# A change to a kernel

A Trainium2 kernel in raw Bass. Each change is traced through the code before it is run; then its result is given, and at the end why.

## The inputs

From the reference program:

~~~python
D_MODEL = 1024
BATCH = 1
SEQ = 256
DEPTH = 2
HEAD_DIM = 64
ROPE_THETA = 10000.0
A_Q_HEADS = 8
A_KV_HEADS = 2
A_WINDOW = 128
A_BLOCK = 128
B_Q_HEADS = 8
B_Q_RANK = 256
B_IDX_HEADS = 8
B_IDX_DIM = HEAD_DIM
B_TOPK_MAX = 256
B_QBLOCK = 128
C_HEADS = 16
C_BLOCK = 256
C_TOPK = 3
C_QCHUNK = 16
D_FF = 4 * D_MODEL
N_EVEN = (DEPTH + 1) // 2
N_ODD = DEPTH // 2
DN_ALPHA = (2 * DEPTH) ** 0.25
DN_BETA = (8 * DEPTH) ** -0.25
LN_EPS = 1e-5
RMS_EPS = 1e-6
AB_WIDTHS = (A_Q_HEADS * HEAD_DIM, A_KV_HEADS * HEAD_DIM, A_KV_HEADS * HEAD_DIM,
             B_Q_RANK, HEAD_DIM, HEAD_DIM, B_IDX_DIM, B_IDX_HEADS)
AB_IN_WIDTH = sum(AB_WIDTHS)
AB_MIX_WIDTH = (A_Q_HEADS + B_Q_HEADS) * HEAD_DIM
C_WIDTH = C_HEADS * HEAD_DIM
GRID_W = 64
NUM_MIXERS = 2
MIX_WIDTH = D_MODEL
A_HEADS = MIX_WIDTH // HEAD_DIM
A_WIN_ROWS = 8
A_WIN_COLS = 16
B_Q_HEADS_2 = MIX_WIDTH // HEAD_DIM
B_KV_HEADS = 4
B_QBLK = 128
ROPE_SECTION = HEAD_DIM // 2
PLE_DIM = 256
NORM_EPS = 1e-6
def setup_inputs(seed=0):
    out = dict(first_inputs(seed))
    for name, value in second_inputs(seed + 1).items():
        if name != "x":
            out[name + "_2"] = value
    return out
def setup_inputs(seed=0):
    import zlib
    import numpy as np
    out = dict(_drawn_inputs(seed))
    spreads = {}
    factors = {'ab_q_norm': 8.0,
     'ab_sinks': 8.0,
     'norm_g_2': 3.835,
     'a_rpb_2': 6.535,
     'b_q_norm_2': 8.0,
     'b_k_norm_2': 8.0,
     'ple_norm_g_2': 4.694}
    for name, (base, spread) in spreads.items():
        noise = np.random.default_rng([zlib.crc32(name.encode()), seed]).standard_normal(out[name].shape)
        drawn = base * np.exp(spread * noise) if base else spread * noise
        out[name] = __import__('jax').numpy.asarray(drawn.astype(out[name].dtype))
    for name, factor in factors.items():
        out[name] = (out[name] * factor).astype(out[name].dtype)
    return out
~~~

## The kernel

This version passes the check below. Parts that the changes do not touch are left out, as marked.

~~~python
from contextlib import ExitStack
import numpy as np
import concourse.bass as bass
from concourse import mybir
F32 = mybir.dt.float32
F32R = mybir.dt.float32r
BF16 = mybir.dt.bfloat16
I32 = mybir.dt.int32
U32 = mybir.dt.uint32
ALU = mybir.AluOpType
ACT = mybir.ActivationFunctionType
AX = mybir.AxisListType.X
P = 128
S = 256
T = S // P
D = 1024
KD = D // P
HD = 64
FF = 4 * D
N_SUB = 4
# ... lines 21 to 23 left out
SCALE = HD ** -0.5
MASKED = -1e30
PICKED = -3e38
GRID = 64
# ... lines 28 to 30 left out
C2 = float(np.float32(np.round((TWO_PI - C1) * 2 ** 20) / 2 ** 20))
C3 = float(np.float32(TWO_PI - C1 - C2))
# ... lines 33 to 44 stand in the diff
N_CONST = _at
N_KEPT = CONST["causal"][0]
VEC_A = {"ada_b": 0, "c": 96}
N_VEC_A = 104
VEC_B = {"ln_g": 0, "ln_b": 32, "norm_g": 64, "ple_g": 80, "q_norm": 96}
N_VEC_B = 98
def constants():
    out = np.zeros((P, N_CONST), np.float32)
    def put(name, value):
        a, b = CONST[name]
        out[:, a:b] = value
    row = np.arange(P)[:, None]
# ... lines 57 to 62 stand in the diff
    put("invf", np.concatenate([inv, inv])[None, :])
    put("sign", np.concatenate([-np.ones(HD // 2), np.ones(HD // 2)])[None, :])
# ... lines 65 to 72 left out
    key = np.arange(GRID)[None, :]
    put("near", np.where((key >= start) & (key < start + 16), 0.0, -MASKED))
# ... lines 75 to 81 stand in the diff
    pair = [0]
    updated = {}
    summed = {}
    def tick(name, n=1):
        count[name] += n
        return count[name]
    def rows():
        return tick("rows")
    def add(kind, **k):
        plan.append({"kind": kind, **k})
        return plan[-1]
    def banks(pairs=None):
        if pairs is None:
            b = 2 * (pair[0] % 2)
            pair[0] += 1
            pairs = (b, b + 1)
        got = [(b, uses[b]) for b in pairs]
# ... lines 99 to 111 stand in the diff
        return add(kind, banks=banks(pairs), job=tick("job"), **k)
    def linear(w, c0, width, kc, lhs, end, between=None):
        return linears([(w, c0, width, kc, lhs, end)], between)[0]
    def opened(w, c0, width, kc, lhs, end, pairs=None):
        held = []
        step = min(4, kc)
        v = w.rearrange("(k p) n -> p k n", p=P)
        def emit(h):
            if h == 0:
                held.extend(banks(pairs))
            n = tile(v[:, h * step:(h + 1) * step, c0:c0 + width], step, width, "split")
            last = h == kc // step - 1
            it = add("tokens", tile=n, kc=step, width=width, lhs=lhs, off=h * step, banks=held, first=h == 0, last=last,
                     cut=cuts[lhs][h], enter=h == 0, half=tick("half"))
            if last:
                it["end"] = end
            return it
        return emit
    def evicted(*items):
        return [(b, used + 1) for it in items for b, used in it["banks"]]
    def linears(ofs, between=None):
# ... lines 133 to 136 left out
        for h in range(2 if ofs[0][3] > 4 else 1):
            for bk, (w, c0, width, kc, lhs, end) in zip(own, ofs):
                step = min(4, kc)
                v = w.rearrange("(k p) n -> p k n", p=P)
                n = tile(v[:, h * step:(h + 1) * step, c0:c0 + width], step, width, "split")
                last = h == kc // step - 1
                it = add("tokens", tile=n, kc=step, width=width, lhs=lhs, off=h * step, banks=bk,
                         first=h == 0, last=last, cut=(cuts if len(ofs) > 1 else known)[lhs][h], enter=h == 0, half=tick("half"))
                if between:
                    between()
                    between = None
                    pair[0] = pair_after
                if last:
# ... lines 150 to 156 stand in the diff
            nb = (n + 1) // 2
            if turned:
                it = turned[half]
# ... lines 160 to 166 stand in the diff
            it["banks"] = it["banks"][:nb]
            if nb == 1:
                uses[it["banks"][0][0] + 1] -= 1
            it["after"] = after or []
            it["high"] = tick("high")
            place = it["banks"][0][0] % 4
            it["emptied"] = cut_of.get(place, 0)
# ... lines 174 to 185 stand in the diff
        got = []
        for i in range(0, len(cols), 2):
            got.append(turn(cols[i:i + 2], (slot + i, slot + i + 1), after, wait, bank=4 + i // 2 % 4, engine=("act", "dve")[i // 2 % 2]))
        return got
    def attention(spec):
# ... lines 191 to 193 left out
        def scores(p, turned, pairs=(2, 3)):
            mode, two = spec[2 * p][0], [i[1:] for i in spec[2 * p:2 * p + 2]]
            held[p] = add("scores", mode=mode, heads=two, g=g0 + p, p=p, banks=banks(pairs), after=evicted(*turned))
        def probs(p):
            add("probs", mode=held[p]["mode"], g=g0 + p, p=p, scores=held[p]["banks"], banks=banks((4, 5)))
        def values(p, after=()):
            return add("values", mode=held[p]["mode"], heads=held[p]["heads"], g=g0 + p, p=p, banks=banks((6,)), after=evicted(*after),
                       turned=evicted(next(i for i in plan if i["kind"] == "probs" and i["g"] == g0 + p)))
# ... lines 202 to 226 stand in the diff
        yb = {n: banks((4 + 2 * n, 5 + 2 * n)) for n in range(2)}
        hid_cut = {}
        enter = {0: True, 1: True}
        need = cuts["ht"]
        def up(g, ada=()):
            for j in range(2):
                bk = banks()
                for h in range(2):
                    c0 = g * 1024 + j * 512 + h * 256
                    n = tile(w1[:, :, c0:c0 + 256], KD, 256, "split")
                    it = add("hidden", tile=n, half=h, banks=bk, cut=need, buf=g % 2, c0=4 * j)
                    if 2 * j + h in ada:
                        ada_tiles(1)
                it["end"] = "hidden"
                it["high"] = tick("high")
                it["emptied"] = cut_of.get(bk[0][0], 0)
                tick("cut", 2)
                cut_of[bk[0][0]] = count["cut"]
            hid_cut[g] = count["cut"]
        def down(g, ada=()):
            for n in range(2):
                for h in range(2):
                    k0 = g * 8 + h * 4
                    t = tile(w2[:, k0:k0 + 4, n * 512:(n + 1) * 512], 4, 512, "split")
                    it = add("tokens", tile=t, kc=4, width=512, lhs=("hid", g % 2), off=h * 4, banks=yb[n],
                             first=g == 0 and h == 0, last=g == 3 and h == 1, cut=hid_cut[g], enter=g == 0 and h == 0, half=tick("half"))
                    if 2 * n + h in ada:
                        ada_tiles(1)
                if g == 3:
                    it["end"] = ("y_ln", n, 2 * layer + 1)
# ... lines 257 to 272 stand in the diff
        return it["rows"]
    def turned_rows(wait, s):
        split_rows("xhat", KD, "ht", wait, ("affine", s))
        next(i for i in plan if i["kind"] == "ln" and i["s"] == s - 1)["cut"] = count["cut"]
    def norm_rms(i):
        add("rms", ssq=count["ssq"], i=i)
    def x_rows(gain, half):
# ... lines 280 to 336 stand in the diff
    r = norm_ln(1)
    turned_rows(r, 2)
# ... lines 339 to 341 left out
    scores, probs, values = attention([("causal", h // 2, h % 2, 8 + h // 2, 2048 + HD * h, h) for h in range(16)])
    turned = {}
# ... lines 344 to 346 left out
    def turn_pair(p, items, wait):
        turned[p] = turn([P * p, D + P * p], (p, 8 + p), evicted(*items), wait)
    pair[0] = 0
# ... lines 350 to 361 stand in the diff
    q[1](0)
    scores(0, [turned[0]])
# ... lines 364 to 376 left out
    o_last = values(3)
# ... lines 378 to 389 left out
    y[1](0)
    o_last = values(7)
# ... lines 392 to 397 stand in the diff
    last_rows = norm_ln(3)
    def stream_rows():
        add("resid", s=3)
        tick("ssq", 4)
    def out_rows(i, steps, col):
        w = R[("a" if i == 0 else "b") + "_w_out_2"][0]
        y = [opened(w, n * 512, 512, KD, "ht", ("y_rms", n), (2 * n, 2 * n + 1)) for n in range(2)]
        def split(half):
# ... lines 406 to 431 left out
    scores, probs, values = attention([("near", h // 2, h % 2, 8 + h // 2, 2048 + HD * h, h) for h in range(16)])
    pair[0] = 0
# ... lines 434 to 483 left out
    pair[0] = 0
    kv, q0 = linears([(w, c0, 512, KD, "ht", ("tok", c0, (2, 0), 512)) for c0 in (1024, 0)], second_half)
    add("qk_rope", what=[(1024, 4, 2560)], gain="k", shared=0, rows=rows(), after=evicted(kv))
    key_rows = count["rows"]
# ... lines 488 to 491 left out
    scores, probs, values = attention([("full", h // 2, h % 2, 8 + h // 4, 1280 + HD * (h // 4), h) for h in range(16)])
    q1(0)
    q1 = q1(1)
    key_turned = [turn([2560 + P * (j + i) for i in range(2)], (8 + j, 9 + j), evicted(kv), key_rows, bank=6 + j // 2) for j in (0, 2)]
    def turn_two(p):
        first = p < 4
        turned[p] = turned[p + 1] = turn([P * p, P * (p + 1)], (p, p + 1), evicted(q0 if first else q1), q0_rows if first else q1_rows,
                                         shared=1 if first else 2)
# ... lines 500 to 515 left out
    def after_full(y, split):
# ... lines 517 to 521 left out
        y[1](0)
        values(7)
# ... lines 524 to 539 stand in the diff
    for i, t in enumerate(tiles):
        t["turn"] = i
    held, filled = [None] * RAW_SLOTS, [0] * RAW_SLOTS
    for t in order:
        slot = min(range(RAW_SLOTS), key=lambda i: (held[i]["turn"] if held[i] else -1, i))
# ... lines 545 to 554 stand in the diff
            return ctx.enter_context(nc.sbuf_tensor(name, shape, dt))
        def sem(name):
            return ctx.enter_context(nc.semaphore(name))
# ... lines 558 to 563 left out
        tok = sb("tok", [P, T, 4 * D])
        qkt = sb("qkt", [P, 16, S])
# ... lines 566 to 568 left out
        full = sb("full", [P, 4, 512])
        probs = sb("probs", [P, 2, 2, T, S])
# ... lines 571 to 575 left out
        vec = sb("vec", [P, N_VEC_A + N_VEC_B])
        cs = sb("cs", [P, 3, KD])
        mod = sb("mod", [P, N_SUB, 3 * KD])
# ... lines 579 to 586 left out
        ssq = sb("ssq", [P, T, 2])
# ... lines 588 to 593 left out
        sums = sb("sums", [P, PAIRS_HELD, T, 2])
# ... lines 595 to 600 left out
        def over(owner, offset, name, shape, dt=F32):
            return nc.alloc_sbuf_tensor_at(name, shape, dt, offset=nc.lookup_mloc(owner).addr + offset)
        w_lo = over(raw, 0, "w_lo", [P, RAW_SLOTS, TILE], F32R)
        hid_hi = over(tok, 0, "hid_hi", [P, 2, KD, S], F32R)
        hid_lo = over(tok, 2 * KD * S * 4, "hid_lo", [P, 2, KD, S], F32R)
# ... lines 606 to 611 stand in the diff
        rpb_rows = over(qkt, 12 * D, "rpb_rows", [16, 7, 128])
        rpb_in_rows = over(probs_t, 0, "rpb_in_rows", [16, 7, 31])
# ... lines 614 to 623 left out
        bank = [ctx.enter_context(nc.psum_tensor(f"bank{b}", [P, 512], F32)) for b in range(8)]
        raw_in = [sem(f"raw_in{i}") for i in range(RAW_SLOTS)]
        const_in = sem("const_in")
# ... lines 627 to 632 stand in the diff
        pad_out = sem("pad_out")
        bias_in = [sem(f"bias_in{i}") for i in range(2)]
        final_in = sem("final_in")
        out_done = sem("out_done")
        high_done = sem("high_done")
# ... lines 638 to 644 stand in the diff
        split_done = sem("split_done")
        scaled = sem("scaled")
        pool_rows = sem("pool_rows")
        rows_ready = sem("rows_ready")
        silu_ready = sem("silu_ready")
# ... lines 650 to 670 left out
        def const(name):
            a, b = CONST[name]
            return consts[:, a:b] if b <= N_KEPT else early_consts[:, a - N_KEPT:b - N_KEPT]
        ident = const("ident")
        sources = {"x": x, "xhat": u, "o": u}
        def raw_tile(t):
            return raw[:, t["slot"], 0:t["kc"] * t["cols"]]
# ... lines 678 to 683 left out
        def source(it, t, c):
            if it["src"] == "cq":
                return tok[:, t, 768 + c * P:768 + (c + 1) * P]
# ... lines 687 to 692 stand in the diff
            else:
                engine.wait_ge(tile_done, it["tile"] + 1)
# ... lines 695 to 718 left out
        def _(sp):
# ... lines 720 to 724 left out
            sp.dma_start(vec_rows[0:32, 1, :], ln_rows[0]).then_inc(vec_in, 16)
            sp.dma_start(vec_rows[32:64, 1, :], ln_rows[1]).then_inc(vec_in, 16)
            for name, a, n in (("norm_g_2", 64, 16), ("ple_norm_g_2", 80, 16), ("ab_q_norm", 96, 2)):
                sp.dma_start(vec_rows[a:a + n, 1, :], R[name].rearrange("l (j p) -> (l j) p", p=P)).then_inc(vec_in, 16)
            with nc.allow_non_contiguous_dma("256 positions"):
                sp.dma_start(pos_i[:, :], R["positions"][0].rearrange("(t p) -> p t", p=P)).then_inc(const_in, 16)
            sp.dma_start(early_consts[:, :], R["consts"][:, N_KEPT:N_CONST]).then_inc(const_in, 16)
            for r, t in enumerate(order):
                if r == 4:
                    sp.dma_start(x[:, :, :], R["x"][0].rearrange("(t p) d -> p t d", p=P)).then_inc(x_in, 16)
                old = t["old"]
# ... lines 736 to 743 stand in the diff
                sp.wait_ge(rows_ready, plan[-1]["rows"] - T + t + 1)
                sp.dma_start(out[0, t * P:(t + 1) * P, :], u[:, t, :]).then_inc(out_done, 16)
            sp.wait_ge(out_done, 16 * T)
        @block.gpsimd
        def _(pool):
            norms = [i for i in plan if i["kind"] == "ln"]
            tables = [i["rows"] for i in plan if i["kind"] == "bias_table"]
            def bias_rows():
                nc.gpsimd.memset(rpb_rows[:, :, :], 0.0).then_inc(pool_step, 1)
                pool.dma_start(rpb_in_rows[:, :, :], R["a_rpb_2"][0, :, 4:11, :]).then_inc(rpb_in, 16)
# ... lines 754 to 761 left out
                for i, part in enumerate((1, 0)):
                    if i:
                        pool.wait_ge(rows_ready, tables[0])
                    for half in range(2):
# ... lines 766 to 768 left out
                        ).then_inc(bias_in[part], 16)
            pool.dma_start(sinks[:, 0, :], R["ab_sinks"][0].partition_broadcast(P)).then_inc(misc_in, 16)
            pool.dma_start(gain[:, 0, :], R["b_q_norm_2"][0].partition_broadcast(P)).then_inc(misc_in, 16)
            pool.dma_start(gain[:, 1, :], R["b_k_norm_2"][0].partition_broadcast(P)).then_inc(misc_in, 16)
            for s in range(N_SUB):
                if s:
# ... lines 775 to 780 stand in the diff
                for t in range(0 if s < 3 else 1, T):
                    pool.wait_ge(rows_ready, norms[s]["rows"] - T + t + 1)
                    if "cut" in norms[s]:
                        pool.wait_ge(split_done, norms[s]["cut"])
# ... lines 785 to 788 left out
            for i in range(2):
                pool.wait_ge(probs_turned, p_after[i])
                pool.dma_start(p_rows[:, :, :], R["p_2"][i, 0].rearrange("(t p) d -> p t d", p=P)).then_inc(p_in[i], 16)
# ... lines 792 to 804 left out
        def _(act):
# ... lines 806 to 811 left out
            def split_high(until):
                for n in range(highs[0], min(until + 1, len(split))):
                    high_part(n)
                highs[0] = max(highs[0], until + 1)
            def high_part(n):
# ... lines 817 to 820 left out
                nc.scalar.activation(split_parts(n)[0], raw_tile(t), ACT.Copy).then_inc(high_done, 1)
            def squares(t, n):
                nc.scalar.activation(junk[:, :], x[:, t, n * 512:(n + 1) * 512], ACT.Square,
                                     accum_out=ssq[:, t, n:n + 1]).then_inc(ssq_ready, 1)
# ... lines 825 to 828 left out
            nc.scalar.activation(cs[:, 1, :], vec[:, VEC_A["c"]:VEC_A["c"] + KD], ACT.Tanh, scale=0.5).then_inc(tanh_ready, 1)
            act.wait_ge(angle_ready, 1)
            nc.scalar.activation(sinr[:, :, :], angle[:, 1, :, :], ACT.Sin).then_inc(sin_ready, 1)
            nc.scalar.activation(cosr[:, :, :], angle[:, 2, :, :], ACT.Sin).then_inc(sin_ready, 1)
            split_high(1)
            for it in plan:
                kind = it["kind"]
                if kind == "turn_split":
                    b, used = it["banks"][0]
                    act.wait_ge(job_done, it["job"])
                    if it["emptied"]:
                        act.wait_ge(split_done, it["emptied"])
                    m = min(2, it["n"])
                    hi = parts(it)[0][:, it["a"]:it["a"] + m, :]
                    if it["affine"] and it["affine"][0] == "affine":
                        act.wait_ge(affine_ready, it["affine"][1] + 1)
                    for c in range(m):
                        dst, ps = full[:, b % 4, c * S:(c + 1) * S], bank[b][:, c * S:(c + 1) * S]
# ... lines 847 to 849 left out
                        elif it["affine"][0] == "affine":
                            ins = nc.scalar.activation(dst, ps, ACT.Identity, scale=aff[:, it["affine"][1], 0, k:k + 1],
                                                       bias=aff[:, it["affine"][1], 1, k:k + 1])
                        else:
                            v = N_VEC_A + it["affine"][1] + k
                            ins = nc.scalar.activation(dst, ps, ACT.Copy, scale=vec[:, v:v + 1])
                    ins.then_inc(bank_free[b], 1)
# ... lines 857 to 862 stand in the diff
                    act.wait_ge(job_done, it["job"])
                    nc.scalar.activation(qkt[:, a:z + 1:z - a, :], bank[b][:, :].rearrange("p (c s) -> p c s", c=2), ACT.Copy)\
                        .then_inc(bank_free[b], 1)
                elif kind in ("tokens", "hidden"):
                    n = it["tile"]
                    split_high(it["ahead"])
                    end = it.get("end")
# ... lines 870 to 946 left out
        def _(pe):
            def enter(banks):
                for b, used in banks:
                    if used:
                        pe.wait_ge(bank_free[b], used)
            for it in plan:
                kind = it["kind"]
                if kind == "turn_vectors":
                    pe.wait_ge(const_in, 48)
                    pe.wait_ge(vec_in, 16 * 7)
                    b, _ = it["banks"][0]
# ... lines 958 to 981 stand in the diff
                    if it["src"] == "x":
                        pe.wait_ge(x_in, 16)
                    if it["wait"] and it["src"] != "xhat":
                        pe.wait_ge(rows_ready, it["wait"])
                    if "updated" in it:
                        how, value = it["updated"]
                        if how == "x":
                            pe.wait_ge(x_ready, value)
# ... lines 990 to 1036 left out
                            nc.tensor.matmul(dst, a_hi[:, c, rows], lo[:, k, :], start=it["first"] and k == 0, stop=False)
# ... lines 1038 to 1114 left out
        def _(dve):
# ... lines 1116 to 1168 left out
                        if n == len(it["what"]) - 1 and t == tiles[-1]:
# ... lines 1170 to 1192 left out
            for j, turn in ((1, 0.0), (2, 0.25)):
# ... lines 1194 to 1204 left out
                    ins.then_inc(angle_ready, 1)
                else:
# ... lines 1207 to 1234 stand in the diff
                elif kind == "first_low":
                    split_low(0)
                elif kind == "rope_tables":
                    dve.wait_ge(sin_ready, 2)
                    for t in range(T):
                        link(nc.vector.tensor_tensor(sinr[:, t, :], sinr[:, t, :], const("sign"), ALU.mult))
                    dve.wait_ge(misc_in, 48)
                    link(nc.vector.tensor_scalar(sinks[:, 1, :], sinks[:, 0, :], -1.0, None, ALU.mult))
                elif kind == "gate_row":
# ... lines 1244 to 1250 stand in the diff
                        for i, first in enumerate((KD * it["s"], 32 + KD * it["s"])):
                            ins = nc.vector.tensor_tensor(aff[:, N_SUB, i, :], vec[:, N_VEC_A + first:N_VEC_A + first + KD], ng, ALU.mult)
# ... lines 1253 to 1255 left out
                        dve.wait_ge(affine_ready, N_SUB + 1)
                elif kind == "turn_split":
                    dve.wait_ge(job_done, it["job"])
# ... lines 1259 to 1269 left out
                                ins = nc.vector.tensor_scalar(dst, ps, aff[:, it["affine"][1], 0, k:k + 1], aff[:, it["affine"][1], 1, k:k + 1],
                                                              ALU.mult, ALU.add)
# ... lines 1272 to 1424 left out
                    nc.vector.tensor_tensor(dst, const("near").unsqueeze(1).broadcast_to([P, 48, GRID]), near_rev[:, :, ::-1], ALU.subtract)\
# ... lines 1426 to 1519 left out
def kernel(**inputs):
# ... lines 1521 to 1523 left out
    arrays, rows = {}, {}
    for name in _INS:
        a = np.ascontiguousarray(inputs[name])
        arrays[f"in_{name}"] = a
        rows[name] = nc.dram_tensor(f"in_{name}", a.shape, mybir.dt.from_np(a.dtype), kind="ExternalInput").ap()
    arrays["in_consts"] = constants()
    rows["consts"] = nc.dram_tensor("in_consts", (P, N_CONST), F32, kind="ExternalInput").ap()
# ... lines 1531 to 1535 left out
~~~

## The check

Each version is built for the chip and then run in the instruction-level simulator with its race detector on. The run must end, and the outputs must be finite and agree with the reference within bounds. A version can fail by a data race, a semaphore race, a deadlock, NaN or inf, wrong values, a read of memory that it has not written, or a refusal by the build. The simulator fills memory that was never written with NaN and refuses most reads of bytes that still belong to an earlier tile.

## Change 1, to the kernel above

~~~diff
--- before.py
+++ after.py
@@ -33,12 +33,15 @@
 ROUND = 1.5 * 2 ** 23
 RSQRT_MAGIC = float(0x5F3759DF)
 TILE = 2048
+ADA_ORDER = ((0, 0), (0, 1), (0, 2), (1, 0), (1, 1), (1, 2), (2, 0), (2, 1), (3, 0), (3, 1), (2, 2), (3, 2))
+LATE = {(3, 0), (3, 1)}
+BY_MATMUL = {(0, 0), (0, 1), (0, 2), (1, 0), (1, 2), (2, 2), (3, 2)}
 RAW_SLOTS = 5
 PAIRS_HELD = 3
 HIGH_SLOTS = 3
 CONST = {}
 _at = 0
-for _name, _n in (("ident", P), ("ones", 1), ("axcos", T * HD), ("axsin", T * HD), ("near", GRID),
+for _name, _n in (("ident", P), ("ones", 1), ("sel", 2), ("axcos", T * HD), ("axsin", T * HD), ("near", GRID),
                   ("causal", P), ("window", P), ("invf", HD), ("sign", HD)):
     CONST[_name] = (_at, _at + _n)
     _at += _n
@@ -57,6 +60,7 @@
     col = np.arange(P)[None, :]
     put("ident", np.eye(P))
     put("ones", 1.0)
+    put("sel", np.stack([np.isin(np.arange(P), (32 * c, 64 + 32 * c)) for c in range(2)], 1))
     put("causal", np.where(col <= row, 0.0, -MASKED))
     put("window", np.where(col > row, 0.0, -MASKED))
     inv = 10000.0 ** (-np.arange(0, HD, 2) / HD)
@@ -75,7 +79,7 @@
     return out
 def make_plan(R):
     plan, tiles = [], []
-    count = {"split": 0, "ada": 0, "job": 0, "rows": 0, "cut": 0, "pair": 0, "index": 0, "gated": 0, "ssq": 0, "high": 0, "x": 0, "half": 0}
+    count = {"split": 0, "ada": 0, "sums": 0, "product": 0, "job": 0, "rows": 0, "cut": 0, "pair": 0, "index": 0, "gated": 0, "ssq": 0, "high": 0, "x": 0, "half": 0}
     cuts = {}
     uses = [0] * 8
     cut_of = {}
@@ -99,13 +103,7 @@
         for b in pairs:
             uses[b] += 1
         return got
-    ride = [0, 1, 0, None]
     def tile(view, kc, cols, kind):
-        if kind == "split" and ride[0]:
-            ride[2] += 1
-            if ride[2] % ride[1] == 0:
-                ride[0] -= 1
-                ada_tiles(1, ride[3])
         tiles.append({"view": view, "kc": kc, "cols": cols, "kind": kind, "n": tick(kind) - 1})
         return tiles[-1]["n"]
     def job(kind, pairs=None, **k):
@@ -150,7 +148,7 @@
                     it["end"] = end
                     ends.append(it)
         return ends
-    def split_rows(src, chunks, dst, wait, affine=None, halves=(0, 1), turned=None, after=None):
+    def split_rows(src, chunks, dst, wait, affine=None, halves=(0, 1), turned=None, after=None, pairs=None):
         for half in halves:
             a = 4 * half
             n = min(4, chunks - a)
@@ -160,7 +158,7 @@
                 plan.append(it)
                 it["kind"] = "turn_split"
             else:
-                it = job("turn_split", None if chunks <= 4 else (4 + 2 * half, 5 + 2 * half), src=src, a=a, n=n, dst=dst,
+                it = job("turn_split", pairs if chunks <= 4 else (4 + 2 * half, 5 + 2 * half), src=src, a=a, n=n, dst=dst,
                          wait=wait, affine=affine)
             if src == "x" and updated:
                 it["updated"] = updated[half]
@@ -174,12 +172,11 @@
             tick("cut", nb)
             cut_of[place] = count["cut"]
             cuts[dst] = (count["cut"] if a == 0 else cuts[dst][0], count["cut"])
-    def gate(s):
-        columns(s, (2,))
-        return gate_row(s)
-    def gate_row(s):
-        b, used = next(i for i in plan if i["kind"] == "columns" and i["s"] == s and i["parts"] == (2,))["banks"][0]
-        return job("gate_row", s=s, columns=(b, used + 1))
+    def gate_row(s, pairs=None):
+        how, value = ada_end[s, 2]
+        it = job("gate_row", pairs, s=s, how=how, after=value)
+        summed[2] = it["job"]
+        return it
     def turn(cols, slots, after, wait=0, shared=0, bank=7, engine="act"):
         return add("turn", cols=cols, slots=slots, after=after, wait=wait, shared=shared, engine=engine, banks=banks((bank,)), job=tick("job"))
     def turn_all(cols, slot, after, wait):
@@ -202,25 +199,36 @@
         return scores, probs, values
     def gated(half, col):
         return add("gated", half=half, col=col + half * 512, n=tick("gated", T))
+    ada_end, ada_bank = {}, {}
     def ada_tiles(n, bank=None):
         first = count["ada"]
+        tick("ada", n)
         for i in range(first, first + n):
-            s, part, k = i // 12, i // 4 % 3, i % 4
+            (s, part), k = ADA_ORDER[i // 4], i % 4
             w = R["ada_w"][s // 2, s % 2].rearrange("(k p) n -> p k n", p=P)
-            tile(w[:, 2 * k:2 * k + 2, part * D:(part + 1) * D], 2, D, "ada")
-            add("ada", n=i, s=s, part=part, k=2 * k, after=summed.get(part) if k == 0 else None)
-    def columns(s, parts, bank=None):
-        assert count["ada"] >= 12 * s + 4 * (parts[-1] + 1)
-        bk = banks(None if bank is None else (bank,))
+            view = w[:, 2 * k:2 * k + 2, part * D:(part + 1) * D]
+            if (s, part) in BY_MATMUL:
+                tile(view, 2, D, "product")
+                if k == 0:
+                    ada_bank[s, part] = banks((bank,))[0]
+                it = add("ada_product", n=tiles[-1]["n"], s=s, part=part, k=2 * k, banks=[ada_bank[s, part]])
+                if k == 3:
+                    end = add("ada_rows", s=s, part=part, banks=[ada_bank[s, part]], products=it["n"] + 1, after=summed.get(part))
+                    ada_end[s, part] = ("rows", evicted(end))
+            else:
+                tile(view, 2, D, "sums")
+                it = add("ada_sum", n=tiles[-1]["n"], s=s, part=part, k=2 * k, after=summed.get(part) if k == 0 and (s, part) not in LATE else None)
+                if k == 3:
+                    ada_end[s, part] = ("sums", 2 * (it["n"] + 1))
+    def columns(s, part, pairs=None):
+        how, value = ada_end[s, part]
+        bk = banks(pairs)
         for b, _ in bk[1:]:
             uses[b] -= 1
-        it = add("columns", s=s, parts=parts, banks=bk[:1], job=tick("job"))
-        for part in parts:
-            summed[part] = it["job"]
-        if 1 in parts:
+        it = add("columns", s=s, part=part, how=how, after=value, banks=bk[:1], job=tick("job"))
+        summed[part] = it["job"]
+        if part == 1:
             add("affine", s=s)
-    def spread(n, every, bank=None):
-        ride[:] = [n, every, 0, bank]
     def mlp(layer, end):
         w1 = R["mlp_w1"][layer].rearrange("(k p) n -> p k n", p=P)
         w2 = R["mlp_w2"][layer].rearrange("(k p) n -> p k n", p=P)
@@ -257,16 +265,17 @@
         each = (0, 1, 2, 3)
         if layer == 0:
             up(0)
-            gate(1)
-            up(1, (1, 3)), down(0, each), up(2, (1, 3)), down(1, each)
-            columns(2, (0, 1))
-            columns(2, (2,))
-            up(3, (1, 3)), down(2, each), down(3, (0, 1))
+            gate_row(1)
+            up(1), down(0, each), up(2), down(1, each), up(3)
+            columns(2, 0)
+            columns(2, 1)
+            down(2, each), down(3, each)
+            ada_tiles(4, 3)
         else:
-            up(0, each), up(1)
-            gate(3)
+            up(0)
+            gate_row(3)
             add("bias_table", rows=rows(), part=1)
-            down(0), up(2), down(1), up(3), down(2), down(3)
+            up(1), down(0), up(2), down(1), up(3), down(2), down(3)
     def norm_ln(s):
         it = add("ln", s=s)
         it["rows"] = tick("rows", 2)
@@ -280,57 +289,90 @@
         split_rows("x", KD, "ht", 0, ("vec", gain), halves=(half,))
     job("turn_vectors")
     uses[1] -= 1
-    ada_tiles(5)
+    ada_tiles(4, 2)
     early = [job("turn_early", (4 + 2 * half, 5 + 2 * half), src="x", a=4 * half, n=4, dst="ht", wait=0,
                  affine=("affine", 0)) for half in range(2)]
     early = [{**it, "turned": True} for it in early]
-    ada_tiles(3)
-    columns(0, (0, 1))
+    columns(0, 0, (0,))
+    ada_tiles(4, 3)
+    columns(0, 1, (1,))
     add("first_low")
     w = R["ab_w_in"][0]
     split_rows("x", KD, "ht", 0, ("affine", 0), turned=early)
-    aq = linear(w, 0, 512, KD, "ht", ("tok", 0, -SCALE, 512))
-    spread(4, 1, 7)
     add("rope_tables")
+    low = opened(w, 512, 512, KD, "ht", ("tok", 512, 1.0, 512), (0, 1))
+    aq = opened(w, 0, 512, KD, "ht", ("tok", 0, -SCALE, 512), (2, 3))
+    keys = opened(w, 1024, 200, KD, "ht", ("tok", 1024, 1.0, 200), (0, 1))
+    low(0)
+    ada_tiles(1, 7)
+    low = low(1)
+    ada_tiles(1)
+    add("low_rank", rows=rows(), after=evicted(low))
+    cq_rows = count["rows"]
+    add("rope", what=[(512, 2, 2304)], rows=rows(), after=evicted(low))
+    ak_rows = count["rows"]
+    aq(0)
+    ada_tiles(1)
+    aq = aq(1)
+    split_rows("cq", 2, "plt", cq_rows, ("vec", VEC_B["q_norm"]), halves=(0,), pairs=(4, 5))
     add("rope", what=[(0, 8, None)], rows=rows(), after=evicted(aq))
     aq_rows = count["rows"]
-    mid = linear(w, 512, 512, KD, "ht", ("tok", 512, 1.0, 512))
-    add("low_rank", rows=rows(), after=evicted(mid))
-    cq_rows = count["rows"]
-    last = linear(w, 1024, 200, KD, "ht", ("tok", 1024, 1.0, 200))
-    split_rows("cq", 2, "plt", cq_rows, ("vec", VEC_B["q_norm"]), halves=(0,))
-    aq_turned = turn_all([0, 128, 256, 384], 0, evicted(aq), aq_rows)
-    biq = linear(R["ab_w_uiq"][0], 0, 512, 2, "plt", ("tok", 1792, 1.0, 512))
-    add("rope", what=[(512, 2, 2304), (1024, 1, 2560), (1152, 1, 2688)], rows=rows(), after=evicted(mid, last))
-    key_rows = count["rows"]
+    ada_tiles(1)
+    keys(0)
+    biq = opened(R["ab_w_uiq"][0], 0, 512, 2, "plt", ("tok", 1792, 1.0, 512), (2, 3))(0)
     add("rope", what=[(1792, 8, None)], rows=rows(), after=evicted(biq))
     biq_rows = count["rows"]
-    bq = linear(R["ab_w_uq"][0], 0, 512, 2, "plt", ("tok", 1280, -SCALE, 512))
-    add("rope", what=[(1280, 8, None)], rows=rows(), after=evicted(bq))
-    ada_tiles(8)
-    key_turned = turn_all([2304, 2432, 2560, 2688], 4, evicted(mid, last), key_rows)
-    biq_turned = turn_all([1792, 1920, 2048, 2176], 12, evicted(biq), biq_rows)
-    bq_turned = turn_all([1280, 1408, 1536, 1664], 8, evicted(bq), count["rows"])
-    gate(0)
-    columns(1, (0, 1))
-    for p in range(4):
-        add("index", heads=[(12 + p, half, 7, 2 * p + half) for half in range(2)], p=p, banks=banks((2 * (p % 2), 2 * (p % 2) + 1)),
-            after=evicted(*key_turned, *biq_turned))
+    keys = keys(1)
+    add("rope", what=[(1024, 1, 2560), (1152, 1, 2688)], rows=rows(), after=evicted(keys))
+    key_rows = count["rows"]
+    bq = opened(R["ab_w_uq"][0], 0, 512, 2, "plt", ("tok", 1280, -SCALE, 512), (2, 3))(0)
+    gate_row(0, (0, 1))
+    aq_turned = turn_all([0, 128, 256, 384], 0, evicted(aq), aq_rows) + turn_all([2304, 2432], 4, evicted(low), ak_rows)
     scores, probs, values = attention([("window", h // 2, h % 2, 4 + h // 4, 640 + HD * (h // 4), h) for h in range(8)]
                                       + [("sparse", 8 + h // 2, h % 2, 6, 1088, 8 + h) for h in range(8)])
-    for i in range(10):
-        if i < 8:
-            scores(i, aq_turned + key_turned + bq_turned, (2 * (i % 2), 2 * (i % 2) + 1))
-        if i >= 2:
-            o_last = values(i - 2, (mid, last))
-        if 1 <= i < 9:
-            probs(i - 1)
-        if i < 4:
-            add("topk", first=4 * i)
-    split_rows("o", KD, "ht", 0, after=evicted(o_last))
-    spread(4, 1)
-    for n in range(2):
-        linear(R["ab_w_out"][0], n * 512, 512, KD, "ht", ("y_ln", n, 0))
+    scores(0, aq_turned)
+    biq_turned = turn_all([1792, 1920, 2048, 2176], 12, evicted(biq), biq_rows)
+    scores(1, []), probs(0)
+    key_turned = turn_all([2560, 2688], 6, evicted(keys), key_rows)
+    def index(p, pairs):
+        add("index", heads=[(12 + p, half, 7, 2 * p + half) for half in range(2)], p=p, banks=banks(pairs),
+            after=evicted(*key_turned, *biq_turned))
+    index(0, (0, 1))
+    scores(2, []), values(0, (low,)), probs(1)
+    index(1, (0, 1))
+    add("rope", what=[(1280, 8, None)], rows=rows(), after=evicted(bq))
+    bq_rows = count["rows"]
+    index(2, (0, 1))
+    scores(3, []), values(1), probs(2)
+    index(3, (0, 1))
+    add("topk", first=0)
+    bq_turned = turn_all([1280, 1408, 1536, 1664], 8, evicted(bq), bq_rows)
+    values(2), probs(3)
+    add("topk", first=4)
+    o_last = values(3)
+    split_rows("o", KD, "ht", 0, halves=(0,), after=evicted(o_last))
+    y = [opened(R["ab_w_out"][0], n * 512, 512, KD, "ht", ("y_ln", n, 0), (2 * n, 2 * n + 1)) for n in range(2)]
+    y[0](0)
+    add("topk", first=8)
+    add("topk", first=12)
+    ada_tiles(4, 7)
+    scores(4, key_turned + bq_turned)
+    ada_tiles(1)
+    scores(5, []), probs(4)
+    ada_tiles(1)
+    scores(6, []), values(4, (low, keys)), probs(5)
+    ada_tiles(1)
+    columns(1, 0, (7,))
+    scores(7, []), values(5), probs(6)
+    ada_tiles(1)
+    values(6), probs(7)
+    y[1](0)
+    columns(1, 1, (7,))
+    o_last = values(7)
+    split_rows("o", KD, "ht", 0, halves=(1,), after=evicted(o_last))
+    y[0](1)
+    y[1](1)
+    ada_tiles(4, 7)
     r = norm_ln(0)
     turned_rows(r, 1)
     mlp(0, None)
@@ -350,12 +392,13 @@
     q[0](0)
     q0 = q[0](1)
     roped(q0, 0)
-    columns(3, (0, 1))
     k[0](0)
     k0 = k[0](1)
+    columns(3, 0, (7,))
+    columns(3, 1, (7,))
     qk_rows = roped(k0, D)
     v[0](0)
-    gate_row(2)
+    gate_row(2, (2, 3))
     v0 = v[0](1)
     turn_pair(0, (q0, k0), qk_rows)
     turn_pair(1, (q0, k0), qk_rows)
@@ -392,6 +435,7 @@
     split_rows("o", KD, "ht", 0, halves=(1,), after=evicted(o_last))
     y[0](1)
     y[1](1)
+    ada_tiles(4, 7)
     r = norm_ln(2)
     turned_rows(r, 3)
     mlp(1, None)
@@ -524,16 +568,16 @@
         split(1)
     out_rows(1, after_full, 1536)
     add("final", ssq=count["ssq"], rows=tick("rows", 2))
-    ordered = [i for i in plan if i["kind"] not in ("ada", "affine", "columns")]
+    ordered = [i for i in plan if i["kind"] not in ("ada_sum", "ada_product", "ada_rows", "affine", "columns")]
     for it, after in zip(ordered, ordered[1:]):
         if "tile" in it:
             late = after["kind"] in ("turn_split", "ln", "index")
             it["ahead"] = it["tile"] + (1 if late else 2)
-    assert ride[0] == 0 and count["ada"] == 12 * N_SUB
+    assert count["ada"] == 12 * N_SUB
     split = [t for t in tiles if t["kind"] == "split"]
     order = tiles[:8] + split[:2]
     for t in tiles[8:]:
-        if t["kind"] == "ada":
+        if t["kind"] != "split":
             order.append(t)
         elif t["n"] + 2 < len(split):
             order.append(split[t["n"] + 2])
@@ -545,10 +589,9 @@
         filled[slot] += 1
         t["slot"], t["full"], t["old"] = slot, 16 * filled[slot], held[slot]
         held[slot] = t
-    adas = [t for t in tiles if t["kind"] == "ada"]
-    return plan, order, split, adas
+    return plan, order, split, [t for t in tiles if t["kind"] == "sums"], [t for t in tiles if t["kind"] == "product"]
 def block_kernel(nc, R, out, toeplitz):
-    plan, order, split, adas = make_plan(R)
+    plan, order, split, sum_tiles, product_tiles = make_plan(R)
     p_after = [2 * (max(i["g"] for i in plan if i["kind"] == "probs" and i["mode"] == mode) + 1) for mode in ("near", "full")]
     with ExitStack() as ctx:
         def sb(name, shape, dt=F32):
@@ -606,6 +649,7 @@
         g_row = over(near_bias, 0, "g_row", [P, D])
         b_row = over(near_bias, 4 * D, "b_row", [P, D])
         ada_sum = over(near_bias, 12 * D, "ada_sum", [P, 3, D])
+        late_sum = over(qkt, 0, "late_sum", [P, 2, D])
         gate_row = over(near_bias, 8 * D, "gate_row", [P, D])
         score = over(plt_hi, 0, "score", [P, T, S])
         near_rev = over(qkt, 0, "near_rev", [P, 48, GRID])
@@ -627,6 +671,7 @@
         vec_in = sem("vec_in")
         x_in = sem("x_in")
         row_in = sem("row_in")
+        gate_in = sem("gate_in")
         p_in = [sem(f"p_in{i}") for i in range(2)]
         misc_in = sem("misc_in")
         rpb_in = sem("rpb_in")
@@ -638,7 +683,8 @@
         low_done = sem("low_done")
         tile_done = sem("tile_done")
         half_done = sem("half_done")
-        ada_done = sem("ada_done")
+        sums_done = sem("sums_done")
+        product_done = sem("product_done")
         job_done = sem("job_done")
         bank_free = [sem(f"bank_free{b}") for b in range(8)]
         high_copied = sem("high_copied")
@@ -687,6 +733,8 @@
             if it["src"][0] == "p":
                 return p_rows[:, t, c * P:(c + 1) * P]
             return sources[it["src"]][:, t, c * P:(c + 1) * P]
+        def sums_of(it):
+            return (late_sum if (it["s"], it["part"]) in LATE else ada_sum)[:, it["part"], :]
         def came(engine, it, t):
             if t == 0:
                 engine.wait_ge(half_done, it["half"])
@@ -736,8 +784,10 @@
                 if old:
                     if old["kind"] == "split":
                         sp.wait_ge(tile_done, old["n"] + 1)
+                    elif old["kind"] == "sums":
+                        sp.wait_ge(sums_done, 2 * (old["n"] + 1))
                     else:
-                        sp.wait_ge(ada_done, 2 * (old["n"] + 1))
+                        sp.wait_ge(product_done, old["n"] + 1)
                 dst = raw_tile(t).rearrange("p (k n) -> p k n", k=t["kc"])
                 sp.dma_start(dst, t["view"]).then_inc(raw_in[t["slot"]], 16)
             for t in range(T):
@@ -775,6 +825,7 @@
                     pool.wait_ge(resid_done, T * s)
                 pool.dma_start(g_row[:, :], R["ln_g"][s // 2, s % 2].partition_broadcast(P)).then_inc(row_in, 16)
                 pool.dma_start(b_row[:, :], R["ln_b"][s // 2, s % 2].partition_broadcast(P)).then_inc(row_in, 16)
+                pool.dma_start(gate_row[:, :], R["ada_b"][s // 2, s % 2, 2 * D:3 * D].partition_broadcast(P)).then_inc(gate_in, 16)
                 if s == 3:
                     bias_rows()
                 pool.wait_ge(row_in, 32 * (s + 1))
@@ -857,6 +908,12 @@
                     act.wait_ge(bank_free[b], used + 1)
                     nc.scalar.activation(hi, full[:, b % 4, 0:m * S].rearrange("p (c s) -> p c s", c=m), ACT.Copy)\
                         .then_inc(high_copied, 1)
+                elif kind == "ada_rows":
+                    b, _ = it["banks"][0]
+                    act.wait_ge(product_done, it["products"])
+                    if it["after"]:
+                        act.wait_ge(job_done, it["after"])
+                    nc.scalar.activation(ada_sum[:, it["part"], 0:512], bank[b][:, :], ACT.Copy).then_inc(bank_free[b], 1)
                 elif kind == "turn" and it["engine"] == "act":
                     b, _ = it["banks"][0]
                     a, z = it["slots"]
@@ -958,24 +1015,51 @@
                     nc.tensor.transpose(bank[b][:, 0:N_VEC_A], vec_rows[0:N_VEC_A, 0, :], ident[0:N_VEC_A, 0:N_VEC_A])
                     nc.tensor.transpose(bank[b][:, N_VEC_A:N_VEC_A + N_VEC_B], vec_rows[0:N_VEC_B, 1, :],
                                         ident[0:N_VEC_B, 0:N_VEC_B]).then_inc(job_done, 1)
+                elif kind == "ada_product":
+                    n = it["n"]
+                    b, _ = it["banks"][0]
+                    if n == 0:
+                        pe.wait_ge(silu_ready, 1)
+                    if it["k"] == 0:
+                        enter(it["banks"])
+                    t = product_tiles[n]
+                    pe.wait_ge(raw_in[t["slot"]], t["full"])
+                    w = raw_tile(t).rearrange("p (k n) -> p k n", k=2)
+                    for i in range(2):
+                        c = cs[:, 0, it["k"] + i:it["k"] + i + 1].broadcast_to([P, 32])
+                        for half in range(2):
+                            g = 32 * (2 * i + half)
+                            mm = nc.tensor.matmul(bank[b][g:g + 32, :], c, w[:, i, half * 512:(half + 1) * 512],
+                                                  start=it["k"] == 0, stop=it["k"] == KD - 2)
+                    mm.then_inc(product_done, 1)
                 elif kind == "columns":
                     enter(it["banks"])
-                    pe.wait_ge(ada_done, 2 * (12 * it["s"] + 4 * (it["parts"][-1] + 1)))
                     b = it["banks"][0][0]
-                    for i in range(KD * len(it["parts"])):
-                        part, j = it["parts"][i // KD], i % KD
-                        mm = nc.tensor.matmul(bank[b][:, i:i + 1], ada_sum[:, part, j * P:(j + 1) * P],
-                                              const("ones")[:, 0:1], start=True, stop=True)
+                    part = it["part"]
+                    if it["how"] == "sums":
+                        pe.wait_ge(sums_done, it["after"])
+                        for j in range(KD):
+                            mm = nc.tensor.matmul(bank[b][:, j:j + 1], sums_of(it)[:, j * P:(j + 1) * P], const("ones"),
+                                                  start=True, stop=True)
+                    else:
+                        enter(it["after"])
+                        for i in range(4):
+                            mm = nc.tensor.matmul(bank[b][:, 2 * i:2 * i + 2], ada_sum[:, part, i * P:(i + 1) * P], const("sel"),
+                                                  start=True, stop=True)
                     mm.then_inc(job_done, 1)
                 elif kind == "gate_row":
                     enter(it["banks"])
-                    b, used = it["columns"]
-                    pe.wait_ge(bank_free[b], used)
+                    if it["how"] == "sums":
+                        pe.wait_ge(sums_done, it["after"])
+                    else:
+                        enter(it["after"])
                     for n, (b, _) in enumerate(it["banks"]):
-                        for j in range(4):
-                            g = 2 * KD + 4 * n + j
-                            mm = nc.tensor.matmul(bank[b][:, j * P:(j + 1) * P], mod[:, it["s"], g:g + 1].broadcast_to([P, P]),
-                                                  ident, start=True, stop=True)
+                        if it["how"] == "sums":
+                            mm = nc.tensor.matmul(bank[b][:, :], const("ones").broadcast_to([P, P]), ada_sum[:, 2, n * 512:(n + 1) * 512],
+                                                  start=True, stop=True)
+                        else:
+                            mm = nc.tensor.matmul(bank[b][:, :], const("sel")[:, n:n + 1].broadcast_to([P, P]), ada_sum[:, 2, 0:512],
+                                                  start=True, stop=True)
                     mm.then_inc(job_done, 1)
                 elif kind == "turn_early" or kind == "turn_split" and not it.get("turned"):
                     enter(it["banks"])
@@ -1207,28 +1291,32 @@
                     link(ins)
             for it in plan:
                 kind = it["kind"]
-                if kind == "ada":
+                if kind == "ada_sum":
                     n, part, k0 = it["n"], it["part"], it["k"]
                     if it["after"]:
                         dve.wait_ge(job_done, it["after"])
-                    ta = adas[n]
+                    ta = sum_tiles[n]
                     dve.wait_ge(raw_in[ta["slot"]], ta["full"])
                     w = raw_tile(ta).rearrange("p (k n) -> p k n", k=2)
-                    dst = ada_sum[:, part, :]
+                    dst = sums_of(it)
                     for i in range(2):
                         c = cs[:, 0, k0 + i:k0 + i + 1]
                         if k0 + i == 0:
                             ins = nc.vector.tensor_scalar(dst, w[:, i, :], c, None, ALU.mult)
                         else:
                             ins = nc.vector.scalar_tensor_tensor(dst, w[:, i, :], c, dst, ALU.mult, ALU.add)
-                        ins.then_inc(ada_done, 1)
-                        dve.wait_ge(ada_done, 2 * n + i + 1)
+                        ins.then_inc(sums_done, 1)
+                        dve.wait_ge(sums_done, 2 * n + i + 1)
                 elif kind == "columns":
                     b, used = it["banks"][0]
                     dve.wait_ge(job_done, it["job"])
-                    at, m = KD * it["parts"][0], KD * len(it["parts"])
-                    bias = vec[:, 3 * KD * it["s"] + at:3 * KD * it["s"] + at + m]
-                    nc.vector.tensor_tensor(mod[:, it["s"], at:at + m], bank[b][:, 0:m], bias, ALU.add).then_inc(bank_free[b], 1)
+                    at = KD * it["part"]
+                    bias = vec[:, 3 * KD * it["s"] + at:3 * KD * it["s"] + at + KD]
+                    dst, src = mod[:, it["s"], at:at + KD], bank[b][:, 0:KD]
+                    if it["how"] == "rows":
+                        dst, bias = (v.rearrange("p (c i) -> p i c", c=2) for v in (dst, bias))
+                        src = src.rearrange("p (i c) -> p i c", c=2)
+                    nc.vector.tensor_tensor(dst, src, bias, ALU.add).then_inc(bank_free[b], 1)
                     dve.wait_ge(bank_free[b], used + 1)
                 elif kind == "affine":
                     affine(it["s"])
@@ -1244,7 +1332,9 @@
                     dve.wait_ge(job_done, it["job"])
                     for n, (b, used) in enumerate(it["banks"]):
                         row = gate_row[:, n * 512:(n + 1) * 512]
-                        nc.vector.tensor_scalar(row, bank[b][:, :], 1.0, None, ALU.add).then_inc(bank_free[b], 1)
+                        if n == 0:
+                            dve.wait_ge(gate_in, 16 * (it["s"] + 1))
+                        nc.vector.scalar_tensor_tensor(row, bank[b][:, :], 1.0, row, ALU.add, ALU.add).then_inc(bank_free[b], 1)
                         dve.wait_ge(bank_free[b], used + 1)
                     if it["s"] == N_SUB - 1:
                         ng = vec[:, N_VEC_A + VEC_B["norm_g"]:N_VEC_A + VEC_B["norm_g"] + KD]
~~~

### Trace

1. The hunks in order.
 - Constants: `ADA_ORDER`, `LATE` and `BY_MATMUL` are added, and a `sel` constant of 2 columns.
 - Plan counters `sums` and `product` replace the use of `ada` as a tile kind; `ride`/`spread` go; `split_rows` takes `pairs`.
 - `gate_row` and `columns` work per part and wait on `ada_end`; `ada_tiles` emits `ada_product` + `ada_rows`, or `ada_sum`.
 - `mlp` and the first sublayer are reordered, with `opened` on banks (0,1) and (2,3) and ada on banks 2, 3 and 7.
 - `order` treats every non-split tile alike.
 - `late_sum` lies over `qkt`; new semaphores `gate_in`, `sums_done`, `product_done`.
 - SP waits by kind; GpSimd loads `gate_row` with the bias; ACT gains `ada_rows`; PE gains `ada_product` and new `columns`/`gate_row`; DVE changes to match.

2. Tile count. `ADA_ORDER` has 12 entries of 4 tiles, 48 in all. Calls in the first sublayer: 4, 4, four single calls, 4, four single calls, 4, which is 24. Layer 0 MLP: `down(0..3, each)` gives 16, then `ada_tiles(4, 3)`, total 44. The `ada_tiles(4, 7)` before `norm_ln(2)` makes 48, so `assert count["ada"] == 12 * N_SUB` holds. The sum blocks are (1,1), (2,0), (2,1), (3,0), (3,1); the other seven are products.

3. Product arithmetic. For k=0, i=0 writes partitions 0 and 32 and i=1 writes 64 and 96. `start=it["k"] == 0` is set once per 32-partition quadrant and `stop` comes at k=6. Do the four starts in one bank clear each other? The Trainium skill's PSUM page puts the zero region at the bank times the quadrants written, so they do not. `sel` column 0 picks rows 0 and 64 (first 512 columns), column 1 picks 32 and 96. In `columns`, output column 2i+c is element block 4c+i; the DVE views `"p (c i) -> p i c"` and `"p (i c) -> p i c"` match that. The values agree with the old sums.

4. Reuse of `ada_sum`. Part 0: (1,0) and (2,0) are guarded by `summed[0]` from columns(0,0) and columns(1,0). Part 1: (1,1) waits for columns(0,1), and (2,1) for columns(1,1). Part 2: `ada_rows` of (1,2), (2,2) and (3,2) wait for gate rows 0, 1 and 2. Each `job_done` wait follows the PE reads, so these overwrites are ordered.

5. `late_sum` occupies bytes 0 to 8191 of `qkt`; `rpb_rows` starts at 12288. DVE writes it during `down(2)` and `down(3)` of layer 0, after the first attention. `columns(3, 0)` and `columns(3, 1)` precede `turn_pair(0, ...)` on PE, and the evicting copies wait for that later job. No overlap in time with those copies is visible in the printed lines.

6. `gate_row` bias load. GpSimd issues it after `resid_done >= T * s`; the DVE waits `gate_in >= 16 * (s + 1)` before the in-place add. For s=1 the GpSimd loop needs the rows and cuts of norm 0, which DVE reaches before `gate_row(1)` in plan order. The lines that increment `resid_done` are left out.

7. Start of the plan, in order: `turn_vectors`; four `ada_product` n=0..3 and `ada_rows` for (0,0) on bank 2; two `turn_early`; `columns(0, 0, (0,))`; then `ada_tiles(4, 3)`, giving products n=4..7 on bank 3 and `ada_rows` for (0,1); `columns(0, 1, (1,))`. Compared with the old order `ada_tiles(5)`, early, `ada_tiles(3)`, `columns`, a columns item now stands between the first four tiles and the next four.

8. Raw slots for those tiles. The first eight tiles are products n=0..7, since no split tile is created earlier. `order = tiles[:8] + split[:2]` with `RAW_SLOTS = 5`, and the slot chosen is the one whose held tile has the lowest `turn`. Tiles 0 to 4 take slots 0 to 4. Tile 5 replaces tile 0, 6 replaces 1, 7 replaces 2. Split 0 replaces tile 3 in slot 3 and split 1 replaces tile 4 in slot 4. With `sp.wait_ge(product_done, old["n"] + 1)`, split 0 needs `product_done >= 4` and split 1 needs `product_done >= 5`.

9. Question: who must run before product n=4, and does ACT need split 1 sooner? PE at columns(0,0): `how` is `"rows"`, so `enter(it["after"])`. The bank entry for (0,0) is (2, 0), because only `turn_vectors` took banks (0,1) before; `evicted` makes it (2, 1). PE therefore waits for `bank_free[2] >= 1`. The writer is ACT's `ada_rows`: `nc.scalar.activation(ada_sum[...], bank[b][:, :], ACT.Copy).then_inc(bank_free[b], 1)`.

10. Where ACT stands at that time. Before its plan loop it executes `split_high(1)`, immediately followed by `for it in plan:`. The loop `range(highs[0], min(until + 1, len(split)))` covers splits 0 and 1 when `highs[0]` starts at 0. `high_part(1)` copies `raw_tile(t)` for split 1. Its wait line is left out, but the copy reads the loaded weights of that slot and the slot belongs to tile 4 until SP's DMA; correct operation needs that load.

11. The cycle follows. ACT in `split_high(1)` needs split 1 in slot 4. SP holds that DMA at `product_done >= 5`. The fifth increment comes from product n=4 on PE. PE stands at columns(0,0), earlier in its stream, on `bank_free[2] >= 1`. That increment is the `ada_rows` instruction on ACT, behind `split_high(1)`. The Trainium skill states that each engine has its own instruction stream and that ScalarE's queue is strict FIFO, so ACT cannot step past the high copy.

12. Can anything else break it? Bank 2 has had no other use, so no other eviction raises `bank_free[2]`. `product_done` is incremented only by `mm.then_inc(product_done, 1)` on PE. Split 0 gets through at 4, split 1 does not. In the old version DVE consumed ada tiles and ACT had no part in that work, so `split_high(1)` before the loop closed without a cycle.

13. Remaining places. For (0,2) on bank 7, the items between its first and fourth product use banks 0 to 5, so no bank is re-entered midway; `cq` on (4,5) returns the unused count of bank 5. Steady-state raw order keeps the oldest tile as the one replaced, and no unissued earlier tile is seen behind it.

14. Ranking. The sums, rows and buffer overlays close in the printed code. The cycle among ACT, SP and PE at the start does not depend on timing: every schedule has PE stop at columns(0,0) with `product_done` at 4 and `bank_free[2]` at 0. The forecast is a hang before any output, found by the simulator or by a deadlock check.

Verdict before the run: it deadlocks (chance of passing: 5 in 100).

### Result

The version deadlocked.

~~~text
DeadlockException: Deadlock detected!
simulate(): machine quiescent with 44 timeline(s) still parked — deadlock:
  core 0 I-1962: parked on SemWait { wait: SyncWait { sync_type: semaphore, id: 128, ant_name: Some("bank_free2"), wait_mode: sem_ge_imm, wait_value: Some(1), wait_reg: None }, receive_overhead_ns: 29 }
  core 0 I-466: parked on SemWait { wait: SyncWait { sync_type: semaphore, id: 138, ant_name: Some("rows_ready"), wait_mode: sem_ge_imm, wait_value: Some(7), wait_reg: None }, receive_overhead_ns: 8 }
  core 0 I-557: parked on SemWait { wait: SyncWait { sync_type: semaphore, id: 104, ant_name: Some("raw_in4"), wait_mode: sem_ge_imm, wait_value: Some(32), wait_reg: None }, receive_overhead_ns: 8 }
[cut]
~~~

## Trying a fix

Steps 8 to 11 found this fault. The message, cut after three of 44 timelines, shows I-1962 on bank_free2 at 1, PE's columns(0, 0) wait, and I-557 on raw_in4 at 32, likely ACT's split 1. ACT must reach ada_rows without split 1; the initial split_high(1) prevents that.

~~~diff
--- before.py
+++ after.py
@@ -882,5 +882,5 @@
             nc.scalar.activation(sinr[:, :, :], angle[:, 1, :, :], ACT.Sin).then_inc(sin_ready, 1)
             nc.scalar.activation(cosr[:, :, :], angle[:, 2, :, :], ACT.Sin).then_inc(sin_ready, 1)
-            split_high(1)
+            split_high(0)
             for it in plan:
                 kind = it["kind"]
~~~

Split 0 needs product_done at 4, which PE reaches before columns(0, 0). ACT then enters the plan and frees bank 2, so PE can run product 4 and SP can load split 1. The first tokens item still calls split_high(2), which covers split 1 in order. The DVE item first_low names only split 0. The main risk is a second fault in the reordered attention or in the left-out waits, which this early stop would have hidden. Chance of passing: 80 in 100.

The patched version passed the check.

The run confirms the cure for the simulator; the patched version was not run on a chip. Split 1's high copy now waits for ACT's first tokens item, behind the opening `ada_rows`, so its head start before the loop is given up and the rest of the change stays. The load list `order = tiles[:8] + split[:2]` is another place where the cycle might be broken; no such edit was run. Tying the `raw_in4` wait to ACT was a guess at left-out lines, marked as likely.

## Why change 1 failed

A wait placed before an engine's plan loop may depend only on work that needs nothing from that loop. This follows from the Trainium skill's architecture page: each engine has its own stream, synchronised only by semaphores. Before the change DVE summed the ada tiles, so ACT's opening copy held up none of that work.

A chip would hang too (not run): the code forms the cycle.

The trace in hindsight. The forecast was right, and steps 8 to 11 decided it. The counts of 24, 44 and 48 tiles also hold. Step 10 rested on a left-out wait in `high_part`; the parked wait on slot 4 likely is that one. Step 6 rested on left-out `resid_done` increments, and step 13's steady-state slot claim was not worked through. The patched version, which differs only in how many splits ACT copies before its loop, passed, so the simulator does not object to either there.

To carry over. When a change makes an engine a link in a chain feeding early work, check what that engine executes before its plan loop, and trace whether those opening waits need ring slots freed only further along the chain.
